# A change to a kernel

A Trainium2 kernel in Tile. Each change is traced through the code before it is run; then its result is given, and at the end why.

## The inputs

From the reference program:

~~~python
D_MODEL = 1024
BATCH = 1
SEQ = 1024
DEPTH = 1
A_HEADS = D_MODEL // 128
A_HEAD_DIM = 64
A_WIDTH = A_HEADS * A_HEAD_DIM
A_PATTERNS = ((128, 1), (512, 4), (2048, 16))
BLK = 128
NEG = -1e30
B_HEADS = D_MODEL // 256
B_EXPAND = 128
B_HEAD_V = 128
B_WIDTH_K = B_HEADS * B_EXPAND
B_WIDTH = B_HEADS * B_HEAD_V
B_CHUNK = 64
FFN_HIDDEN = ((8 * D_MODEL // 3 + 255) // 256) * 256
PLE_DIM = 256
EPS = 1e-6
IN_SIZES = (A_WIDTH, A_WIDTH, A_WIDTH,
            B_WIDTH_K, B_WIDTH_K, B_WIDTH, B_WIDTH,
            D_MODEL, D_MODEL)
IN_TOTAL = sum(IN_SIZES)
IN_SPLITS = [int(s) for s in np.cumsum(IN_SIZES)[:-1]]
kernel_name = "hybrid_dilated_attn_hgrn2_gated_merge"
_first_inputs = setup_inputs
_narrow_inputs = setup_inputs
_drawn_inputs = setup_inputs
def setup_inputs(seed: int = 0) -> dict:
    key = jax.random.key(seed)
    ks = jax.random.split(key, 20)
    nrm = lambda k, shape, fan_in: jax.random.normal(k, shape, jnp.float32) * (fan_in ** -0.5)
    gain = lambda k, shape: 1.0 + 0.01 * jax.random.normal(k, shape, jnp.float32)
    return {
        "x": jax.random.normal(ks[0], (BATCH, SEQ, D_MODEL), jnp.float32),
        "p": jax.random.normal(ks[1], (DEPTH, BATCH, SEQ, PLE_DIM), jnp.float32),
        "norm_mix": gain(ks[2], (DEPTH, D_MODEL)),
        "w_in": nrm(ks[3], (DEPTH, D_MODEL, IN_TOTAL), D_MODEL),
        "hg_lb": 0.1 * jax.random.normal(ks[4], (DEPTH + 1, B_WIDTH_K), jnp.float32),
        "hg_norm": gain(ks[5], (DEPTH, B_HEAD_V)),
        "w_a_up": nrm(ks[6], (DEPTH, A_WIDTH, D_MODEL), A_WIDTH),
        "w_b_up": nrm(ks[7], (DEPTH, B_WIDTH, D_MODEL), B_WIDTH),
        "w_out": nrm(ks[8], (DEPTH, D_MODEL, D_MODEL), D_MODEL),
        "norm_ffn": gain(ks[9], (DEPTH, D_MODEL)),
        "w_gu": nrm(ks[10], (DEPTH, D_MODEL, 2 * FFN_HIDDEN), D_MODEL),
        "w_down": nrm(ks[11], (DEPTH, FFN_HIDDEN, D_MODEL), FFN_HIDDEN),
        "norm_ple": gain(ks[12], (DEPTH, D_MODEL)),
        "w_pe": nrm(ks[13], (DEPTH, PLE_DIM, D_MODEL), PLE_DIM),
        "w_pg": nrm(ks[14], (DEPTH, D_MODEL, D_MODEL), D_MODEL),
        "norm_final": gain(ks[15], (D_MODEL,)),
    }
def setup_inputs(seed=0):
    import zlib
    import numpy as np
    out = dict(_first_inputs(seed))
    spreads = {}
    factors = {}
    for name, (base, spread) in spreads.items():
        noise = np.random.default_rng([zlib.crc32(name.encode()), seed]).standard_normal(out[name].shape)
        drawn = base * np.exp(spread * noise) if base else spread * noise
        out[name] = __import__('jax').numpy.asarray(drawn.astype(out[name].dtype))
    for name, factor in factors.items():
        out[name] = (out[name] * factor).astype(out[name].dtype)
    return out
def setup_inputs(seed=0):
    out = dict(_narrow_inputs(seed))
    wider = {'norm_mix': 8.82, 'hg_norm': 12.0, 'norm_ffn': 9.75, 'norm_ple': 12.0, 'norm_final': 6.44}
    for name, times in wider.items():
        mean = out[name].mean()
        out[name] = (mean + times * (out[name] - mean)).astype(out[name].dtype)
    return out
def setup_inputs(seed=0):
    import zlib
    import numpy as np
    out = dict(_drawn_inputs(seed))
    spreads = {}
    factors = {'norm_ple': 3.035}
    for name, (base, spread) in spreads.items():
        noise = np.random.default_rng([zlib.crc32(name.encode()), seed]).standard_normal(out[name].shape)
        drawn = base * np.exp(spread * noise) if base else spread * noise
        out[name] = __import__('jax').numpy.asarray(drawn.astype(out[name].dtype))
    for name, factor in factors.items():
        out[name] = (out[name] * factor).astype(out[name].dtype)
    return out
~~~

## The kernel

This version passes the check below. Parts that the changes do not touch are left out, as marked.

~~~python
import math
from collections import deque
from contextlib import ExitStack
from itertools import chain, islice
import numpy as np
import concourse.bass as bass
import concourse.tile as tile
from concourse import mybir
from concourse._compat import with_exitstack
F32 = mybir.dt.float32
F32R = mybir.dt.float32r
U8 = mybir.dt.uint8
AF = mybir.ActivationFunctionType
ALU = mybir.AluOpType
PSUM = bass.MemoryType.PSUM
DRAM = bass.MemoryType.DRAM
P = 128
S = 1024
D = 1024
KD = D // P
NTOK = S // P
AW = 512
NPAIR = 4
HB = 4
FH = 2816
NF = FH // P
ORDER = (1, 5, 7, 2, 3, 4, 6)
DOWN_ORDER = (1, 5, 2, 6, 3, 7, 4)
NH = NF // 2
PARTS = ((0, 4), (4, 4), (8, 3))
WARM = 12
NSTART = 4
LEAD, EVERY = (1, 1), (1, 2)
Y_ROW, Y_PV, Y_START = (0.4, 0.9), (0.6, 0.8), 0.5
SCALE_A, SCALE_B = 0.9, (1.6, 1.3, 1.3, 1.3, 1.0)
EPS = 1e-6
LEVELS = (1, 2, 4, 8, 16, 32, 64)
V_MIX, V_FFN, V_PLE, V_FIN, V_LB0, V_LB1, V_HGN = 0, 8, 16, 24, 32, 36, 40
NVEC = 41
class Ring:
    count = 0
    def __init__(self, pool, tags):
        self.pool, self.tags, self.n = pool, list(tags), 0
    def next(self, shape, dtype, name):
        tag = self.tags[self.n % len(self.tags)]
        self.n += 1
        Ring.count += 1
        return self.pool.tile(list(shape), dtype, tag=tag, name=f"{name}_{Ring.count}")
class Filler:
    def __init__(self):
        self.queue, self.credit = deque(), 0.0
    def add(self, gen):
        self.queue.append(gen)
        return gen
    def step(self):
        gen = self.queue[0]
        try:
            return next(gen)
        except StopIteration:
            self.queue.popleft()
            return 0.0
    def run(self, us):
        self.credit += us
        while self.queue and self.credit > 0:
            self.credit -= self.step()
        if not self.queue:
            self.credit = 0.0
    def finish(self, gen=None):
        while self.queue if gen is None else gen in self.queue:
            self.step()
    def along(self, steps, scale):
        for us in steps:
            self.run(us * scale)
def drain(gen):
    for _ in gen:
        pass
def beside(steps, prep):
    for us in steps:
        next(prep, None)
        yield us
    drain(prep)
@with_exitstack
def block_kernel(ctx: ExitStack, tc: tile.TileContext, a: dict, out: bass.AP):
    nc = tc.nc
    pe, dve, act, pool = nc.tensor, nc.vector, nc.scalar, nc.gpsimd
    cp = ctx.enter_context(tc.tile_pool(name="cp", bufs=1))
    sm = ctx.enter_context(tc.tile_pool(name="sm", bufs=8))
    sb = ctx.enter_context(tc.tile_pool(name="sb", bufs=1))
    ps = ctx.enter_context(tc.tile_pool(name="ps", bufs=1, space=PSUM))
    dr = ctx.enter_context(tc.tile_pool(name="dr", bufs=1, space=DRAM))
    def ring(ids):
        return Ring(sb, [f"s{i}" for i in ids])
    def half_ring(ids):
        return Ring(sb, [f"h{i}" for i in ids])
    def pring(*tags):
        return Ring(ps, tags)
    ident = cp.tile([P, P], F32, name="ident")
    ones = cp.tile([P, P], F32, name="ones")
    lmask = cp.tile([P, len(LEVELS), P // 2], U8, name="lmask")
    vec = cp.tile([P, NVEC], F32, name="vec")
    eps = cp.tile([P, 1], F32, name="eps")
    ones_r = cp.tile([P, P], F32R, name="ones_r")
# ... lines 103 to 105 left out
    def f32(t):
        return t.bitcast(F32)
    RAW, HI, LO = ring(range(0, 3)), ring(range(3, 6)), ring([8, 6, 7])
    def weight(src, shape, hi_ring=None, lo_ring=None):
        raw = RAW.next(shape, F32, "wr")
        nc.sync.dma_start(raw, src)
        hi = (hi_ring or HI).next(shape, F32R, "wh")
        lo = (lo_ring or LO).next(shape, F32R, "wl")
        pool.tensor_scalar(hi, raw, 1.0, 0.0, ALU.mult, ALU.add)
        dve.tensor_sub(lo, raw, f32(hi))
        return hi, lo
    def weight_parts(src, shape):
        raw, hi, lo = RAW.next(shape, F32, "wr"), HI.next(shape, F32R, "wh"), LO.next(shape, F32R, "wl")
        def part(j):
            ks = slice(4 * j, 4 * j + 4)
            nc.sync.dma_start(raw[:, ks], src[:, ks])
            pool.tensor_scalar(hi[:, ks], raw[:, ks], 1.0, 0.0, ALU.mult, ALU.add)
            dve.tensor_sub(lo[:, ks], raw[:, ks], f32(hi)[:, ks])
        return (hi, lo), part
    def gemm_steps(dst, w, x, c0, n, ks, first=True, last=True):
        hi, lo = w
        for k in ks:
            xh, xl = x[k]
            pe.matmul(dst, hi[:, k, :], xh[:, c0 : c0 + n], start=first and k == ks[0], stop=False)
            pe.matmul(dst, hi[:, k, :], xl[:, c0 : c0 + n], start=False, stop=False)
            pe.matmul(dst, lo[:, k, :], xh[:, c0 : c0 + n], start=False, stop=last and k == ks[-1])
            yield 3 * 0.214 * n / 512
    def gemm(*args, **kw):
        drain(gemm_steps(*args, **kw))
    def newton(y, acc, tmp):
        dve.tensor_mul(tmp, y, y)
        dve.scalar_tensor_tensor(tmp, tmp, -0.5, acc, op0=ALU.mult, op1=ALU.mult)
        dve.scalar_tensor_tensor(y, tmp, 1.5, y, op0=ALU.add, op1=ALU.mult)
    def rstd_rep(dst, sq, bank, inv, t1, t2, first=True):
        pe.matmul(bank, ones, sq, start=first, stop=True)
        act.activation(dst, bank, AF.Abs_reciprocal_sqrt, bias=eps, scale=inv)
        act.activation(t1, bank, AF.Identity, bias=eps, scale=inv)
        newton(dst, t1, t2)
    def split(src, hr, lr):
        h, l = hr.next([P, S], F32R, "h"), lr.next([P, S], F32R, "l")
        act.copy(h, src)
        dve.tensor_sub(l, src, f32(h))
        return h, l
    def split_gain(src, gcol, hi, lo):
        act.activation(hi, src, AF.Identity, scale=vec[:, gcol : gcol + 1])
        dve.scalar_tensor_tensor(lo, src, vec[:, gcol : gcol + 1], f32(hi), op0=ALU.mult, op1=ALU.subtract)
    halves = c0, c1 = slice(0, 512), slice(512, 1024)
    def block(slots, src, eng=dve):
        t = slots.next([P, 2, 512], F32R, "B")
        act.copy(t[:, 0], src)
        eng.tensor_sub(t[:, 1], src, f32(t)[:, 0])
        return t[:, 0], t[:, 1]
    def right_b11(f, i, n, slots):
        return block(slots, f[i][:, c0])
    def right_t1(f, i, n, slots, eng=dve):
        dve.tensor_sub(f[i][:, c0], f[i][:, c1], f[i][:, c0])
        return block(slots, f[i][:, c0], eng)
    def right_t3(f, i, n, slots, eng=dve):
        pool.tensor_sub(f[i][:, c1], f[i + n][:, c1], f[i][:, c1])
        return block(slots, f[i][:, c1], eng)
    def right_b21(f, i, n, slots):
        return block(slots, f[i + n][:, c0])
    def right_b22(f, i, n, slots):
        return block(slots, f[i + n][:, c1])
    def right_t4(f, i, n, slots, t2=None, eng=dve):
        if t2 is None:
            t2 = f[i + n][:, c1]
            pool.tensor_sub(t2, t2, f[i][:, c0])
        dve.tensor_sub(f[i + n][:, c0], f[i + n][:, c0], t2)
        return block(slots, f[i + n][:, c0], eng)
    def right_t2(f, i, n, slots, t2=None, eng=dve):
        return block(slots, f[i + n][:, c1] if t2 is None else t2, eng)
    RIGHT = {1: right_b11, 5: right_t1, 7: right_t3, 2: right_b21, 3: right_b22, 4: right_t4, 6: right_t2}
    def product_part(dst, q, right, more, first, last):
        for k, (bh, bl) in enumerate(right):
            end = last and k == len(right) - 1
            pe.matmul(dst, q[:, 0, k], bh, start=first and not more and k == 0, stop=False, skip_group_check=more)
            pe.matmul(dst, q[:, 0, k], bl, start=False, stop=False, skip_group_check=more)
            pe.matmul(dst, q[:, 1, k], bh, start=False, stop=end, skip_group_check=more)
    def winograd(units, qr, sr, after=()):
# ... lines 186 to 203 left out
        left_gen, ahead, unit_gen = chain(lefts(), after), [], iter(enumerate(units))
        banks = (pring("b0", "b1", "b2", "ov"), pring("pt0", "pt1", "sp"))
        def next_left():
            ahead.extend(islice(left_gen, len(qr.tags) - len(ahead)))
            return ahead.pop(0)
        def product(dst, n, right, more):
            product_part(dst, next_left(), right[:n], more, True, True)
        def unit(right, tr):
            i, (_, _, n) = next(unit_gen)
            if i % 2 == 0:
                b1, b2, b3, b4 = (banks[0].next([P, 512], F32, "u") for _ in range(4))
            else:
                b1, b2 = (banks[1].next([P, 512], F32, "u") for _ in range(2))
                b34 = banks[1].next([P, 2, 512], F32, "u")
                b3, b4 = b34[:, 0], b34[:, 1]
            m, v = tr.next([P, 2, 512], F32, "m"), tr.next([P, 2, 512], F32, "v")
            bank = {1: b1, 2: b1, 3: b4, 4: b3, 5: b4, 6: b2, 7: b3}
            kept = {1: m[:, 0], 5: m[:, 1]}
            m57, u = v[:, 0], v[:, 1]
            for j in ORDER:
                product(bank[j], n, right[j], j in (2, 3, 4))
                if j in kept:
                    act.copy(kept[j], bank[j])
                if j == 7:
                    dve.tensor_add(m57, b3, kept[5])
                if j == 6:
                    dve.tensor_add(u, b2, kept[1])
                yield j, {2: b1, 3: b4, 4: b3, 7: m57, 6: u}.get(j)
        return unit, next_left
    H = ring(range(9, 25))
    SQ = ring([48])
    MS = pring("pt0", "pt1")
    TMP = ring([37, 38])
    w_s0, part_0 = weight_parts(a["w_in"][20], [P, KD, P])
    w_s1, part_1 = weight_parts(a["w_in"][21], [P, KD, P])
    XR, SQT = ring(range(25, 33)), ring(range(33, 37))
# ... lines 240 to 242 left out
    scratch = cp.tile([P, 1], F32, name="scratch")
    act.activation(scratch, eps, AF.Square)
    warm = MS.next([P, 512], F32, "warm")
    for _ in range(WARM):
# ... lines 247 to 250 left out
        for c, cs in enumerate(halves if k == 0 else [slice(0, S)]):
# ... lines 252 to 270 left out
    rs = ring([46]).next([P, S], F32, "rs")
    t1, t2 = TMP.next([P, S], F32, "t"), TMP.next([P, S], F32, "t")
    for c in range(2):
        cs = slice(c * 512, c * 512 + 512)
        rstd_rep(rs[:, cs], sqs[:, cs], MS.next([P, 512], F32, "ms"), 1.0 / D, t1[:, cs], t2[:, cs])
    MM = pring("b0", "b1", "b2", "sp", "ov")
    QK, VR, PT = ring(range(25, 34)), ring([39, 37, 38, 40, 36, 2, 5, 7]), ring([45, 48])
    PR = (ring([34, 35]), ring(range(41, 45)))
    EV, OT = half_ring([0, 1, 2]), half_ring([3])
    ya_dram = dr.tile([NPAIR, P, S], F32, name="ya_dram")
    yb_dram = dr.tile([HB, P, S], F32, name="yb_dram")
    sg_dram = dr.tile([16, P, S], F32, name="sg_dram")
    qk_dram = dr.tile([2 * NPAIR, P, S], F32, name="qk_dram")
    hg_dram = {n: dr.tile([HB, P, S], F32, name=f"hg{n}_dram") for n in "fkqg"}
    def proj_chunk(dst, w, c):
        cs = slice(c * 512, c * 512 + 512)
        b = MM.next([P, 512], F32, "mm")
        yield from gemm_steps(b, w, xg, c * 512, 512, range(KD))
        dve.tensor_mul(dst, b, rs[:, cs])
# ... lines 290 to 294 left out
        for cs in halves:
# ... lines 296 to 305 left out
    def nat_gemm(b, wts, t):
        ts_ = slice(t * P, (t + 1) * P)
        for k in range(KD):
            hi, lo = wts[k // 4]
            xh, xl = xg[k]
            pe.matmul(b, xh[:, ts_], hi[:, k % 4, :], start=(k == 0), stop=False)
            pe.matmul(b, xh[:, ts_], lo[:, k % 4, :], start=False, stop=False)
            pe.matmul(b, xl[:, ts_], hi[:, k % 4, :], start=False, stop=(k == KD - 1))
            yield 3 * 0.107
    def v_gemm(half, vs):
        wts = [weight(a["w_v"][half, j], [P, 4, 256]) for j in range(2)]
        for t in range(NTOK):
# ... lines 318 to 328 left out
    def gate_row(j):
        return (j % 2) * 8 + j // 2
    def gate_gemm(j, w=None):
        w = w or weight(a["w_in"][20 + j], [P, KD, P])
        for c in range(2):
            ev = EV.next([P, 512], F32, "gt")
            yield from proj_chunk(ev, w, c)
            nc.sync.dma_start(sg_dram[gate_row(j)][:, c * 512 : c * 512 + 512], ev)
    SEG = {1: (256,), 2: (256,), 3: (384,), 4: (512,), 5: (512, 256), 6: (512, 256), 7: (512, 384), 8: (512, 512)}
    def attend_rows(g, qkh, rows):
        q, kh, kl = qkh
        pr2 = None
        for i in range(4 * g, 4 * g + 4):
            n = (i + 1) * P
            sp = ps.tile([P, S], F32, tag="sp", name=f"sp{Ring.count}")
# ... lines 344 to 356 left out
            m = sm.tile([P, 1], F32, tag="m", name="m")
            den = sm.tile([P, 1], F32, tag="den", name="den")
            rd = sm.tile([P, 1], F32, tag="rd", name="rd")
# ... lines 360 to 368 left out
    def attend_values(p, h, g, rows, vs):
        hh = (2 * p + h) % 4
        s_, o_ = slice(64 * h, 64 * h + 64), slice(64 - 64 * h, 128 - 64 * h)
        ov = ps.tile([P, 512], F32, tag="ov", name=f"ov{p}{h}{g}")
        nj = 4 * g + 4
        def pv(j, c0, pth):
            lv = vs[j // 2][:, j % 2, hh].rearrange("p a d -> p (a d)")
            pe.matmul(ov[:, c0:], lv, pth[:, 0, c0:], start=(j == 0), stop=False)
            pe.matmul(ov[:, c0:], lv, pth[:, 1, c0:], start=False, stop=(j == nj - 1))
        behind = None
        for j in range(nj):
            i0 = max(0, j - 4 * g)
            pt = ps.tile([P, 512], F32, tag=f"pt{j % 2}", name=f"pt{p}{h}{g}{j}")
# ... lines 382 to 397 left out
    def together(values, rows, lead, every):
        yield from islice(rows, lead)
        for n, us in enumerate(values):
            yield us
            if n % every == every - 1:
                yield from islice(rows, 1)
        yield from rows
    HP = pring("sp", "pt0", "pt1", "ov")
    VN = ring([39, 37, 38, 40])
    FR, QR, GR, KR = ring([25, 29]), ring([26, 30]), ring([27, 28]), ring([33, 34])
    GS, AR = ring([31, 32]), ring([41, 7])
    QD, KN, ST = ring([42, 43]), ring([44]), ring([45])
    N1, N2, N3 = ring([48]), ring([47]), ring([36])
    def ib_gemm(half, vn):
        wts = [weight(a["w_ib"][half, j], [P, 4, 256]) for j in range(2)]
        vn += [VN.next([P, 4, 256], F32, "vn") for _ in range(2)]
        for t in range(NTOK):
            b = MM.next([P, 512], F32, "mm")[:, :256]
            yield from nat_gemm(b, wts, t)
            act.activation(vn[t // 4][:, t % 4, :], b, AF.Identity, scale=rn[:, t : t + 1])
    def hg_parts(hd):
        res = {n: r.next([P, S], F32, n) for n, r in (("f", FR), ("k", KR), ("q", QR), ("g", GR))}
        for n, t in res.items():
            nc.sync.dma_start(t, hg_dram[n][hd])
        return res
# ... lines 423 to 428 left out
        at, last = 0, f
# ... lines 430 to 437 left out
    def double(hl, res):
        view = lambda t: t.rearrange("p (n two h) -> p n two h", two=2, h=hl)
        whole = res["whole"][hl].rearrange("p (n two) -> p n two", two=2)
        kv, qv = view(res["k"]), view(res["qd"])
        eng = pool if hl == LEVELS[-1] else dve
        for t, half in ((kv, 0), (qv, 1)):
            by = whole[:, :, 1 - half : 2 - half]
            eng.tensor_mul(t[:, :, half, :], t[:, :, half, :], by if hl == 1 else by.to_broadcast([P, S // (2 * hl), hl]))
# ... lines 446 to 504 left out
        t1, t2 = N1.next([P, S], F32, "t1"), N2.next([P, S], F32, "t2")
# ... lines 506 to 523 left out
    lb, oml = cp.tile([P, HB], F32, name="lb"), cp.tile([P, HB], F32, name="oml")
    e0, e1 = cp.tile([P, HB], F32, name="e0"), cp.tile([P, HB], F32, name="e1")
# ... lines 526 to 535 left out
    TB = ([33, 34, 35, 36], [41, 42, 43, 44], [25, 29, 45, 48], [26, 30, 27, 31])
    right = {j: [] for j in (5, 7, 4, 6)}
    right[1], right[2], right[3] = (
        [(h[:, cs], l[:, cs]) for h, l in xg[k0 : k0 + 4]] for k0, cs in ((0, c0), (4, c0), (4, c1))
    )
# ... lines 541 to 545 left out
        for j, slot in zip((5, 7, 4, 6), TB[i]):
# ... lines 547 to 552 left out
    proj_unit, _ = winograd([(a["w_in"][i], a["w_in"][j], 4) for i, j in units], ring(range(3, 8)), ring([28, 32]))
    TG, EO = ring([37, 38, 39]), ring([40, 47, 8])
    def proj_dst(j):
        if j < 8:
            return qk_dram[j]
        return hg_dram["fg"[j % 2]][j // 2 - 4] if j < 16 else hg_dram["q"][j - 16]
    rn = cp.tile([P, NTOK], F32, name="rn")
    for tiles in units:
        done = dict(proj_unit(right, TG))
        e0, e1 = (EO.next([P, S], F32, "pj") for _ in range(2))
        dve.tensor_add(e0[:, c1], done[3], done[6])
        dve.tensor_add(e1[:, c0], done[4], done[6])
        pool.tensor_add(e1[:, c1], done[7], done[6])
        if tiles[0] < 8:
            dve.scalar_tensor_tensor(e0[:, c0], done[2], -0.125, rs[:, c0], op0=ALU.mult, op1=ALU.mult)
            dve.scalar_tensor_tensor(e0[:, c1], e0[:, c1], -0.125, rs[:, c1], op0=ALU.mult, op1=ALU.mult)
        else:
            dve.tensor_mul(e0[:, c0], done[2], rs[:, c0])
            dve.tensor_mul(e0[:, c1], e0[:, c1], rs[:, c1])
        pool.tensor_mul(e1, e1, rs)
        if 8 <= tiles[0] < 16:
            hd = tiles[0] // 2 - 4
# ... lines 575 to 590 left out
    MA, YA = ring(range(17, 25)), ring(range(9, 17))
    ya, ma = [], []
    def gates_a(d0):
        for d in range(d0, d0 + 4):
            ma.append(MA.next([P, S], F32, "ma"))
            nc.sync.dma_start(ma[d], sg_dram[d])
        for m in ma[d0:]:
            act.activation(m, m, AF.Sigmoid)
    def ya_parts():
        for j in range(NPAIR):
            yr = RAW.next([P, S], F32, "yr")
            nc.sync.dma_start(yr, ya_dram[j])
            ya.append(split(yr, YA, YA))
        yield 0.0
    def merge_a(d):
        w = weight(a["w_up"][d][:, :4], [P, 4, P])
        if d % 4 == 0:
            gates_a(d)
        m = ma[d]
        for c, cs in enumerate(halves):
            b = MM.next([P, 512], F32, "mm")
            yield from gemm_steps(b, w, ya, c * 512, 512, range(4))
            dve.tensor_mul(m[:, cs], b, m[:, cs])
    fill = Filler()
    gates = iter(range(NSTART, 16))
    def add_gates(n=None):
        for j in islice(gates, n):
            fill.add(gate_gemm(j))
# ... lines 619 to 621 left out
    MM = pring("b0", "b1", "b2")
    NB = ring([47]).next([P, S], F32, "nb")
    nc.sync.dma_start(NB, a["nb"])
    drain(v_gemm(0, vs[0]))
    RAW, HI, LO = ring([0, 1]), ring([3, 4]), ring([8, 6])
# ... lines 627 to 631 left out
    for (p, h, g), after in zip(groups, groups[1:] + [None]):
# ... lines 633 to 644 left out
        next_rows, ahead = [], iter(())
# ... lines 646 to 652 left out
    RAW, HI, LO = ring([0, 1, 2]), ring([3, 4, 5]), ring([8, 6])
    def overlapped(hd):
        front = chain(hg_start(hg[hd]) if hd else (), hg_scores(hg[hd])) if hd < HB else iter(())
        if hd:
            for us in hg_output(hd - 1, vn[(hd - 1) // 2], **hg[hd - 1]):
                yield us
                yield from islice(front, 1)
        if hd + 1 < HB:
            hg.append(hg_parts(hd + 1))
        yield from front
# ... lines 663 to 671 left out
    MM = pring("b0", "b1", "b2", "sp", "pt0", "pt1", "ov")
    def mm():
        return MM.next([P, 512], F32, "mm")
    LO = ring([8, 6, 7])
    YB, SG, MH = ring([27, 33, 37, 39, 31, 32, 43, 44]), ring([35, 36, 34, 40]), ring(range(9, 25))
    yb, mx, later = [], [], []
    def split_half(src, hl, cs):
        act.copy(hl[0][:, cs], src[:, cs])
        dve.tensor_sub(hl[1][:, cs], src[:, cs], f32(hl[0])[:, cs])
# ... lines 681 to 690 left out
        for cs in halves:
# ... lines 692 to 700 left out
    x1_dram = dr.tile([KD, P, S], F32, name="x1_dram")
    act_dram = dr.tile([NF, P, S], F32, name="act_dram")
    def pair(r, name):
        return [r.next([P, 512], F32, name) for _ in range(2)]
    def square(d, c, x, sums, sq_ring, eng):
        if d == 0:
            act.activation(sums[c], x, AF.Square)
        else:
            sq = sq_ring.next([P, 512], F32, "sq")
            act.activation(sq, x, AF.Square)
            eng.tensor_add(sums[c], sums[c], sq)
    def token_scale(rs, sums, tmps):
        for c in range(2):
            rstd_rep(rs[c], sums[c], mm(), 1.0 / D, tmps[0], tmps[1])
    RS = dict(zip(ORDER, [list(range(j, j + 4)) for j in (35, 39, 43, 9, 13, 17, 21)]))
    SUMS, RS2 = half_ring([0, 1]), half_ring([2, 3])
    XS, XG = ring([25, 26]), ring(range(27, 35))
    SLOTS = {j: ring(r) for j, r in RS.items()}
    sums = pair(SUMS, "sums")
    xs, right = [None] * KD, {j: [] for j in ORDER}
    for d in (0, 4, 1, 5, 2, 6, 3, 7):
# ... lines 722 to 728 left out
        for b, cs in zip(bs, halves):
# ... lines 730 to 733 left out
        xs[d] = g
        for c, cs in enumerate(halves):
            act.activation(g[:, cs], x[:, cs], AF.Identity, scale=vec[:, V_FFN + d : V_FFN + d + 1])
        for j in ORDER[:2] if d < 4 else ORDER[2:3]:
            right[j].append(RIGHT[j](xs, d % 4, 4, SLOTS[j]))
        if d >= 4:
            f = xs[d - 4]
            pool.tensor_sub(f[:, c0], g[:, c1], f[:, c0])
        for c, cs in enumerate(halves):
            square(d, c, x[:, cs], sums, RS2, pool)
    for j in ORDER[3:]:
        t2 = [(xs[i][:, c0],) if j in (4, 6) else () for i in range(4)]
        right[j] = [RIGHT[j](xs, i, 4, SLOTS[j], *t2[i]) for i in range(4)]
    first_dram = dr.tile([NH, P, 2, 512], F32, name="first_dram")
    second_dram = dr.tile([NH, P, 2, 512], F32, name="second_dram")
    t_dram = {j: dr.tile([NH, P, 512], F32, name=f"t{j}_dram") for j in (5, 7, 4, 6)}
    down_src = {1: first_dram[:, :, 0], 2: second_dram[:, :, 0], 3: second_dram[:, :, 1]}
    down_src.update({j: t for j, t in t_dram.items()})
    S_SLOTS = [ring([i]) for i in range(16, 22)]
    def down_lefts():
        need = {1: ((0, 0),), 5: ((1, 0), (1, 1)), 2: ((0, 1),), 6: ((0, 0),), 3: ((0, 1),), 7: ((0, 0), (1, 0)), 4: ((1, 1),)}
        sums = {}
        for j in DOWN_ORDER:
            for d in range(4):
                for p, (k0, n) in enumerate(PARTS):
                    raw = RAW.next([P, 2, n, P], F32, "w")
                    for i, (row, half) in enumerate(need[j]):
                        nc.sync.dma_start(raw[:, i], a[f"w_dn{p}"][d + 4 * row, half])
                    x, src = raw[:, 0], raw[:, 0]
                    if j == 5:
                        if p == 0:
                            sums[d, 0] = S_SLOTS[d].next([P, 2, n, P], F32, "s")
                        if p == 2 and d % 2 == 0:
                            sums[d, 2] = S_SLOTS[4 + d // 2].next([P, 2, n, P], F32, "s")
                    if j in (5, 6, 3):
                        src = sums[d - d % 2, 2][:, d % 2] if p == 2 else sums[d, 0][:, p]
                        if j == 5:
                            dve.tensor_add(src, x, raw[:, 1])
                        elif j == 6:
                            dve.tensor_sub(src, src, x)
                        else:
                            dve.tensor_sub(src, x, src)
                    if j == 7:
                        dve.tensor_sub(src, x, raw[:, 1])
                    q = QR.next([P, 2, n, P], F32R, "q")
                    act.copy(q[:, 0], src)
                    dve.tensor_sub(q[:, 1], src, f32(q)[:, 0])
                    yield q
    T, QR = ring([29, 30, 31, 34, 8]), ring(range(3, 8))
    ffn_unit, next_left = winograd(
        [(a["w_gu"][2 * ft], a["w_gu"][2 * ft + 1], 4) for ft in range(NF)], QR, ring([47, 48]), down_lefts()
    )
    BT, TT, TH = ring([25, 26]), ring([27]), half_ring([0, 1])
    DOWN_SLOTS = ring([28, 32, 33] + RS[1] + RS[5]), ring(RS[7] + RS[2] + RS[3][:3])
    STAGE = ring([26, 27])
    def down_rights(n, right):
        for i0 in range(0, NH, 2):
            m = min(2, NH - i0)
            t = STAGE.next([P, 2, 512], F32, "st")
            nc.sync.dma_start(t[:, :m], down_src[DOWN_ORDER[n]][i0 : i0 + m].rearrange("i p t -> p i t"))
            for i in range(m):
                right.append(block(DOWN_SLOTS[n % 2], t[:, i]))
                yield
    rs, down_right = None, {n: [] for n in range(len(DOWN_ORDER))}
    for ft in range(NF):
        done = {}
        if ft == NF - 1:
            ahead = down_rights(0, down_right[0])
        for j, r in ffn_unit(right, T):
            done[j] = r
            if ft == NF - 1:
                for _ in islice(ahead, {1: 6, 5: 5}.get(j, 0)):
                    pass
            if j == 2 and rs is not None:
                gs = T.next([P, S], F32, "gs")
                dve.tensor_mul(gs[:, c0], r, rs[0])
                act.activation(gs[:, c0], gs[:, c0], AF.Silu)
        if rs is None:
            rs = pair(RS2, "rs")
            t = ring([33]).next([P, 2, 512], F32, "t")
            token_scale(rs, sums, [t[:, 0], t[:, 1]])
            gs = T.next([P, S], F32, "gs")
            dve.tensor_mul(gs[:, c0], done[2], rs[0])
            act.activation(gs[:, c0], gs[:, c0], AF.Silu)
        us = T.next([P, S], F32, "us")
        if ft >= NH:
            bt = BT.next([P, 2, 512], F32, "bt")
            nc.sync.dma_start(bt[:, 0], first_dram[ft - NH, :, 1])
            nc.sync.dma_start(bt[:, 1], t_dram[5][ft - NH])
        dve.tensor_add(gs[:, c1], done[3], done[6])
        dve.tensor_mul(gs[:, c1], gs[:, c1], rs[1])
        act.activation(gs[:, c1], gs[:, c1], AF.Silu)
        dve.tensor_add(us[:, c0], done[4], done[6])
        pool.tensor_add(us[:, c1], done[7], done[6])
        dve.tensor_mul(us[:, c0], us[:, c0], gs[:, c0])
        dve.tensor_mul(us[:, c1], us[:, c1], gs[:, c1])
        halves_of = us.rearrange("p (c t) -> p c t", c=2)
# ... lines 831 to 845 left out
    XA, KEEP, OUT = ring([29, 30, 31, 34, 16, 17, 18, 19]), [ring([22, 23]), ring([24, 25])], ring([8, 48])
    xa, sums, x3 = {}, pair(SUMS, "sums"), {}
    SQ2 = ring([47])
    X3 = ring(RS[7] + RS[2] + [13, 14, 15, 20, 21, 24, 25, 26])
    def bank_set(n):
        if n == 0:
            return [ps.tile([P, 512], F32, tag=t, name=f"dn{t}{Ring.count}") for t in ("b0", "b1", "b2", "ov")]
        two = ps.tile([P, 2, 512], F32, tag="sp", name=f"dnsp{Ring.count}")
        one = [ps.tile([P, 512], F32, tag=t, name=f"dn{t}{Ring.count}") for t in ("pt0", "pt1")]
        return [*one, two[:, 0], two[:, 1]]
    def kept_tiles(r, name):
        pairs = [r.next([P, 2, 512], F32, name) for _ in range(2)]
        return [pairs[d // 2][:, d % 2] for d in range(4)]
    def residual(i):
        xa[i] = XA.next([P, S], F32, "xa")
        nc.sync.dma_start(xa[i], x1_dram[i])
        return xa[i]
    def next_norm(i, c):
        if i not in x3:
            x3[i] = X3.next([P, S], F32R, "xh"), X3.next([P, S], F32R, "xl")
        x, cs = xa[i][:, halves[c]], halves[c]
        split_gain(x, V_PLE + i, x3[i][0][:, cs], x3[i][1][:, cs])
        square(i, c, x, sums, SQ2, pool)
    def down_result(j, d, b):
        if j == 1:
            act.copy(u[d], b)
        if j == 5:
            act.copy(m57[d], b)
        if j == 2:
            t = OUT.next([P, 512], F32, "t")
            x = residual(d)
            dve.tensor_mul(t, b, rs[0])
            dve.tensor_add(x[:, c0], x[:, c0], t)
        if j == 6:
            dve.tensor_add(u[d], b, u[d])
        if j == 3:
            t = OUT.next([P, 512], F32, "t")
            dve.tensor_add(t, b, u[d])
            dve.tensor_mul(t, t, rs[1])
            dve.tensor_add(xa[d][:, c1], xa[d][:, c1], t)
        if j == 7:
            t, x = OUT.next([P, 512], F32, "t"), residual(d + 4)
            dve.tensor_add(m57[d], b, m57[d])
            dve.tensor_add(t, m57[d], u[d])
            dve.tensor_mul(t, t, rs[1])
            dve.tensor_add(x[:, c1], x[:, c1], t)
            dve.tensor_mul(u[d], u[d], rs[0])
            pool.tensor_add(x[:, c0], x[:, c0], u[d])
        if j == 4:
            t, x = OUT.next([P, 512], F32, "t"), xa[d + 4]
            dve.tensor_mul(t, b, rs[0])
            dve.tensor_add(x[:, c0], x[:, c0], t)
    u, m57 = kept_tiles(KEEP[0], "u"), kept_tiles(KEEP[1], "m57")
    banks = {}
    for n, j in enumerate(DOWN_ORDER):
# ... lines 901 to 903 left out
        ahead = down_rights(n + 1, down_right[n + 1]) if n + 1 < len(DOWN_ORDER) else iter(())
        for d in range(4):
# ... lines 906 to 908 left out
            for _ in islice(ahead, 3):
                pass
            if j == 4:
                for c in range(2):
                    next_norm(d, c)
                next_norm(d + 4, 1)
    for d in range(4):
        next_norm(d + 4, 0)
    x3 = [x3[i] for i in range(KD)]
    PX, PW = ring([41, 23, 47, 48]), ring([38, 42, 28, 7])
    WH, WL = ring([3, 4, 33, 35]), ring([5, 6, 36, 37])
    RF, T4 = ring([27, 22]), ring([8, 32, 39, 40])
# ... lines 921 to 926 left out
    rs = None
    sumf, rf = RF.next([P, S], F32, "sumf"), RF.next([P, S], F32, "rf")
    def ple(d, w, c0, n):
        nonlocal rs
        cs = slice(c0, c0 + n)
        b = mm()[:, :n]
        gemm(b, w, x3, c0, n, range(KD))
        if rs is None:
            rs = pair(RS2, "rs3")
            token_scale(rs, sums, [T4.next([P, 512], F32, "t") for _ in range(2)])
        hi, lo = wpe[d // 4]
        o = (d % 4) * P
        b2 = mm()[:, :n]
        gemm(b2, (hi[:, :, o : o + P], lo[:, :, o : o + P]), px, c0, n, range(2))
        t = T4.next([P, 512], F32, "t")[:, :n]
        dve.tensor_mul(t, b, rs[c0 // 512][:, c0 % 512 : c0 % 512 + n])
        act.activation(t, t, AF.Sigmoid)
        if d == KD - 1 and c0 + n == S:
            act.activation(scratch, t[:, :1], AF.Abs_reciprocal_sqrt)
            g, t = t, T4.next([P, 512], F32, "t")[:, :n]
        else:
            g = t
        dve.tensor_mul(t, b2, g)
        x = xa[d][:, cs]
        dve.tensor_add(x, x, t)
        if d == 0:
            act.activation(sumf[:, cs], x, AF.Square)
        else:
            if d == KD - 1 and c0 + n == S:
                dve.tensor_mul(t, x, x)
            else:
                act.activation(t, x, AF.Square)
            if d < KD - 1:
                pool.tensor_add(sumf[:, cs], sumf[:, cs], t)
        act.activation(x, x, AF.Identity, scale=vec[:, V_FIN + d : V_FIN + d + 1])
        return t
    OS = ring([25, 26])
    later = []
    def finish(c0, n, t, last):
        cs = slice(c0, c0 + n)
        t1, t2 = (T4.next([P, 512], F32, "t")[:, :n] for _ in range(2))
# ... lines 968 to 977 left out
        def scaled(d):
            x = xa[d][:, cs]
            (pool if d % 2 else dve).tensor_mul(x, x, rf[:, cs])
            nc.sync.dma_start(out[d][:, cs], x)
        later.extend((scaled, d) for d in range(KD))
    for d in range(4):
        w = weight(a["w_pg"][d], [P, KD, P], WH, WL)
        for cs in halves:
            ple(d, w, cs.start, 512)
    wpg = [weight(a["w_pg"][d], [P, KD, P], WH, WL) for d in range(4, KD)]
    T4 = ring([8, 32, 39, 40, 38, 42, 0, 1, 2])
    for c0, n in ((0, 512), (512, 256), (768, 256)):
# ... lines 990 to 1006 left out
        right = np.arange(P).reshape(-1, 2, h)[:, 1].reshape(1, -1)
        lm.append((s // (2 * h) == right // (2 * h)) & (s % (2 * h) < h))
    lm = np.stack(lm, 1)
    return nb, lm.astype(np.float32), np.eye(P, dtype=np.float32)
def _tiles(w):
    k, n = w.shape
    return np.ascontiguousarray(w.reshape(k // P, P, n // P, P).transpose(2, 1, 0, 3))
def _strips(w):
    return np.ascontiguousarray(w.reshape(2, 4, P, 2, 256).transpose(3, 0, 2, 1, 4))
# ... lines 1016 to 1039 left out
        "w_pg": _tiles(i["w_pg"][0]),
# ... lines 1041 to 1045 left out
def kernel(**inputs):
# ... lines 1047 to 1050 left out
    args = {
        k: nc.dram_tensor(k, v.shape, mybir.dt.from_np(v.dtype), kind="ExternalInput").ap() for k, v in arrays.items()
    }
    o = nc.dram_tensor("outT", (KD, P, S), F32, kind="ExternalOutput").ap()
# ... lines 1055 to 1060 left out
~~~

## The check

Each version is built for the chip and then run in the instruction-level simulator with its race detector on. The run must end, and the outputs must be finite and agree with the reference within bounds. A version can fail by a data race, a semaphore race, a deadlock, NaN or inf, wrong values, a read of memory that it has not written, or a refusal by the build. The simulator fills memory that was never written with NaN and refuses most reads of bytes that still belong to an earlier tile. Tile gives a tile its slot at its first write; tiles of one tag take their slots in the order in which the code first writes them, while other ready work may be reordered; a deadlock over slots is found when the kernel is built.

## Change 1, to the kernel above

~~~diff
--- before.py
+++ after.py
@@ -24,7 +24,7 @@
 HB = 4
 FH = 2816
 NF = FH // P
-ORDER = (1, 5, 7, 2, 3, 4, 6)
+ORDER = (1, 2, 6, 7, 5, 3, 4)
 DOWN_ORDER = (1, 5, 2, 6, 3, 7, 4)
 NH = NF // 2
 PARTS = ((0, 4), (4, 4), (8, 3))
@@ -208,7 +208,7 @@
             return ahead.pop(0)
         def product(dst, n, right, more):
             product_part(dst, next_left(), right[:n], more, True, True)
-        def unit(right, tr):
+        def unit(right, tr, dst):
             i, (_, _, n) = next(unit_gen)
             if i % 2 == 0:
                 b1, b2, b3, b4 = (banks[0].next([P, 512], F32, "u") for _ in range(4))
@@ -216,19 +216,16 @@
                 b1, b2 = (banks[1].next([P, 512], F32, "u") for _ in range(2))
                 b34 = banks[1].next([P, 2, 512], F32, "u")
                 b3, b4 = b34[:, 0], b34[:, 1]
-            m, v = tr.next([P, 2, 512], F32, "m"), tr.next([P, 2, 512], F32, "v")
-            bank = {1: b1, 2: b1, 3: b4, 4: b3, 5: b4, 6: b2, 7: b3}
-            kept = {1: m[:, 0], 5: m[:, 1]}
-            m57, u = v[:, 0], v[:, 1]
+            m = tr.next([P, 2, 512], F32, "m")
+            bank = {1: b1, 6: b1, 5: b1, 2: b2, 3: b3, 7: b4, 4: b4}
+            kept = {1: m[:, 0], 6: m[:, 1], 5: m[:, 0]}
             for j in ORDER:
-                product(bank[j], n, right[j], j in (2, 3, 4))
+                product(bank[j], n, right[j], j in (6, 5, 4))
                 if j in kept:
-                    act.copy(kept[j], bank[j])
-                if j == 7:
-                    dve.tensor_add(m57, b3, kept[5])
-                if j == 6:
-                    dve.tensor_add(u, b2, kept[1])
-                yield j, {2: b1, 3: b4, 4: b3, 7: m57, 6: u}.get(j)
+                    act.copy(kept[j], b1)
+                if j in dst:
+                    dve.tensor_add(dst[j], b4 if j == 5 else bank[j], kept[6 if j == 4 else 5])
+                yield j
         return unit, next_left
     H = ring(range(9, 25))
     SQ = ring([48])
@@ -558,17 +555,14 @@
         return hg_dram["fg"[j % 2]][j // 2 - 4] if j < 16 else hg_dram["q"][j - 16]
     rn = cp.tile([P, NTOK], F32, name="rn")
     for tiles in units:
-        done = dict(proj_unit(right, TG))
         e0, e1 = (EO.next([P, S], F32, "pj") for _ in range(2))
-        dve.tensor_add(e0[:, c1], done[3], done[6])
-        dve.tensor_add(e1[:, c0], done[4], done[6])
-        pool.tensor_add(e1[:, c1], done[7], done[6])
-        if tiles[0] < 8:
-            dve.scalar_tensor_tensor(e0[:, c0], done[2], -0.125, rs[:, c0], op0=ALU.mult, op1=ALU.mult)
-            dve.scalar_tensor_tensor(e0[:, c1], e0[:, c1], -0.125, rs[:, c1], op0=ALU.mult, op1=ALU.mult)
-        else:
-            dve.tensor_mul(e0[:, c0], done[2], rs[:, c0])
-            dve.tensor_mul(e0[:, c1], e0[:, c1], rs[:, c1])
+        for j in proj_unit(right, TG, {2: e0[:, c0], 3: e0[:, c1], 4: e1[:, c0], 5: e1[:, c1]}):
+            if j in (2, 3):
+                e = e0[:, halves[j - 2]]
+                if tiles[0] < 8:
+                    dve.scalar_tensor_tensor(e, e, -0.125, rs[:, halves[j - 2]], op0=ALU.mult, op1=ALU.mult)
+                else:
+                    dve.tensor_mul(e, e, rs[:, halves[j - 2]])
         pool.tensor_mul(e1, e1, rs)
         if 8 <= tiles[0] < 16:
             hd = tiles[0] // 2 - 4
@@ -734,47 +728,61 @@
         xs[d] = g
         for c, cs in enumerate(halves):
             act.activation(g[:, cs], x[:, cs], AF.Identity, scale=vec[:, V_FFN + d : V_FFN + d + 1])
-        for j in ORDER[:2] if d < 4 else ORDER[2:3]:
+        for j in (1, 5) if d < 4 else (2,):
             right[j].append(RIGHT[j](xs, d % 4, 4, SLOTS[j]))
         if d >= 4:
             f = xs[d - 4]
             pool.tensor_sub(f[:, c0], g[:, c1], f[:, c0])
+            right[6].append(RIGHT[6](xs, d - 4, 4, SLOTS[6], f[:, c0]))
+            right[7].append(RIGHT[7](xs, d - 4, 4, SLOTS[7]))
         for c, cs in enumerate(halves):
             square(d, c, x[:, cs], sums, RS2, pool)
-    for j in ORDER[3:]:
-        t2 = [(xs[i][:, c0],) if j in (4, 6) else () for i in range(4)]
-        right[j] = [RIGHT[j](xs, i, 4, SLOTS[j], *t2[i]) for i in range(4)]
+    right[3] = [RIGHT[3](xs, i, 4, SLOTS[3]) for i in range(4)]
+    right[4] = [RIGHT[4](xs, i, 4, SLOTS[4], xs[i][:, c0]) for i in range(4)]
     first_dram = dr.tile([NH, P, 2, 512], F32, name="first_dram")
     second_dram = dr.tile([NH, P, 2, 512], F32, name="second_dram")
     t_dram = {j: dr.tile([NH, P, 512], F32, name=f"t{j}_dram") for j in (5, 7, 4, 6)}
     down_src = {1: first_dram[:, :, 0], 2: second_dram[:, :, 0], 3: second_dram[:, :, 1]}
     down_src.update({j: t for j, t in t_dram.items()})
+    left_dram = {j: [dr.tile([4, P, n, P], F32, name=f"s{j}_{p}_dram") for p, (_, n) in enumerate(PARTS)] for j in (5, 7)}
+    LS = ring([28, 32])
+    def down_sums():
+        for d in range(4):
+            for p, (_, n) in enumerate(PARTS):
+                for j in (5, 7):
+                    raw = LS.next([P, 2, n, P], F32, "ls")
+                    other = (d + 4, 1) if j == 5 else (d, 0)
+                    nc.sync.dma_start(raw[:, 0], a[f"w_dn{p}"][other])
+                    nc.sync.dma_start(raw[:, 1], a[f"w_dn{p}"][d + 4, 0])
+                    (dve.tensor_add if j == 5 else dve.tensor_sub)(raw[:, 0], raw[:, 0], raw[:, 1])
+                    nc.sync.dma_start(left_dram[j][p][d], raw[:, 0])
+                    yield
     S_SLOTS = [ring([i]) for i in range(16, 22)]
     def down_lefts():
-        need = {1: ((0, 0),), 5: ((1, 0), (1, 1)), 2: ((0, 1),), 6: ((0, 0),), 3: ((0, 1),), 7: ((0, 0), (1, 0)), 4: ((1, 1),)}
+        need = {1: (0, 0), 2: (0, 1), 6: (0, 0), 3: (0, 1), 4: (1, 1)}
         sums = {}
         for j in DOWN_ORDER:
             for d in range(4):
                 for p, (k0, n) in enumerate(PARTS):
                     raw = RAW.next([P, 2, n, P], F32, "w")
-                    for i, (row, half) in enumerate(need[j]):
-                        nc.sync.dma_start(raw[:, i], a[f"w_dn{p}"][d + 4 * row, half])
-                    x, src = raw[:, 0], raw[:, 0]
-                    if j == 5:
+                    src = x = raw[:, 0]
+                    if j in need:
+                        row, half = need[j]
+                        nc.sync.dma_start(x, a[f"w_dn{p}"][d + 4 * row, half])
+                    else:
+                        nc.sync.dma_start(x, left_dram[j][p][d])
+                    if j == 6:
+                        nc.sync.dma_start(raw[:, 1], left_dram[5][p][d])
                         if p == 0:
-                            sums[d, 0] = S_SLOTS[d].next([P, 2, n, P], F32, "s")
+                            sums[d, 0] = S_SLOTS[d].next([P, 2, 4, P], F32, "s")
                         if p == 2 and d % 2 == 0:
                             sums[d, 2] = S_SLOTS[4 + d // 2].next([P, 2, n, P], F32, "s")
-                    if j in (5, 6, 3):
+                    if j in (6, 3):
                         src = sums[d - d % 2, 2][:, d % 2] if p == 2 else sums[d, 0][:, p]
-                        if j == 5:
-                            dve.tensor_add(src, x, raw[:, 1])
-                        elif j == 6:
-                            dve.tensor_sub(src, src, x)
+                        if j == 6:
+                            dve.tensor_sub(src, raw[:, 1], x)
                         else:
                             dve.tensor_sub(src, x, src)
-                    if j == 7:
-                        dve.tensor_sub(src, x, raw[:, 1])
                     q = QR.next([P, 2, n, P], F32R, "q")
                     act.copy(q[:, 0], src)
                     dve.tensor_sub(q[:, 1], src, f32(q)[:, 0])
@@ -784,7 +792,7 @@
         [(a["w_gu"][2 * ft], a["w_gu"][2 * ft + 1], 4) for ft in range(NF)], QR, ring([47, 48]), down_lefts()
     )
     BT, TT, TH = ring([25, 26]), ring([27]), half_ring([0, 1])
-    DOWN_SLOTS = ring([28, 32, 33] + RS[1] + RS[5]), ring(RS[7] + RS[2] + RS[3][:3])
+    DOWN_SLOTS = ring([28, 32, 33] + RS[1] + RS[2]), ring(RS[7] + RS[5] + RS[3][:3])
     STAGE = ring([26, 27])
     def down_rights(n, right):
         for i0 in range(0, NH, 2):
@@ -795,36 +803,34 @@
                 right.append(block(DOWN_SLOTS[n % 2], t[:, i]))
                 yield
     rs, down_right = None, {n: [] for n in range(len(DOWN_ORDER))}
+    to_sum = down_sums()
     for ft in range(NF):
-        done = {}
+        gs, us = T.next([P, S], F32, "gs"), T.next([P, S], F32, "us")
         if ft == NF - 1:
             ahead = down_rights(0, down_right[0])
-        for j, r in ffn_unit(right, T):
-            done[j] = r
+        def gate(c):
+            g = gs[:, halves[c]]
+            dve.tensor_mul(g, g, rs[c])
+            act.activation(g, g, AF.Silu)
+        for j in ffn_unit(right, T, {2: gs[:, c0], 3: gs[:, c1], 4: us[:, c0], 5: us[:, c1]}):
             if ft == NF - 1:
-                for _ in islice(ahead, {1: 6, 5: 5}.get(j, 0)):
+                for _ in islice(ahead, {1: 7, 2: 4}.get(j, 0)):
                     pass
-            if j == 2 and rs is not None:
-                gs = T.next([P, S], F32, "gs")
-                dve.tensor_mul(gs[:, c0], r, rs[0])
-                act.activation(gs[:, c0], gs[:, c0], AF.Silu)
+            if j in (2, 3) and rs is not None:
+                gate(j - 2)
         if rs is None:
             rs = pair(RS2, "rs")
             t = ring([33]).next([P, 2, 512], F32, "t")
             token_scale(rs, sums, [t[:, 0], t[:, 1]])
-            gs = T.next([P, S], F32, "gs")
-            dve.tensor_mul(gs[:, c0], done[2], rs[0])
-            act.activation(gs[:, c0], gs[:, c0], AF.Silu)
-        us = T.next([P, S], F32, "us")
+            gate(0)
+            gate(1)
+        if 0 < ft < NF - 2:
+            for _ in islice(to_sum, 1 + (ft % 3 == 0)):
+                pass
         if ft >= NH:
             bt = BT.next([P, 2, 512], F32, "bt")
             nc.sync.dma_start(bt[:, 0], first_dram[ft - NH, :, 1])
             nc.sync.dma_start(bt[:, 1], t_dram[5][ft - NH])
-        dve.tensor_add(gs[:, c1], done[3], done[6])
-        dve.tensor_mul(gs[:, c1], gs[:, c1], rs[1])
-        act.activation(gs[:, c1], gs[:, c1], AF.Silu)
-        dve.tensor_add(us[:, c0], done[4], done[6])
-        pool.tensor_add(us[:, c1], done[7], done[6])
         dve.tensor_mul(us[:, c0], us[:, c0], gs[:, c0])
         dve.tensor_mul(us[:, c1], us[:, c1], gs[:, c1])
         halves_of = us.rearrange("p (c t) -> p c t", c=2)
@@ -843,10 +849,14 @@
             nc.sync.dma_start(t_dram[6][i], t23[:, 0])
             nc.sync.dma_start(t_dram[4][i], t4)
             nc.sync.dma_start(t_dram[7][i], t23[:, 1])
-    XA, KEEP, OUT = ring([29, 30, 31, 34, 16, 17, 18, 19]), [ring([22, 23]), ring([24, 25])], ring([8, 48])
+    XA, KEEP, OUT = ring([29, 30, 31, 34, 16, 17, 18, 19]), [ring([22, 23]), ring([24, 25])], ring([8])
     xa, sums, x3 = {}, pair(SUMS, "sums"), {}
-    SQ2 = ring([47])
-    X3 = ring(RS[7] + RS[2] + [13, 14, 15, 20, 21, 24, 25, 26])
+    X3 = ring(RS[7] + RS[5] + [13, 14, 15, 20, 21, 24, 25, 26])
+    temps, squares = OUT.next([P, 2, 512], F32, "t"), ring([47]).next([P, 2, 512], F32, "sq")
+    turn = {"t": 0, "sq": 0}
+    def temp():
+        turn["t"] += 1
+        return temps[:, turn["t"] % 2]
     def bank_set(n):
         if n == 0:
             return [ps.tile([P, 512], F32, tag=t, name=f"dn{t}{Ring.count}") for t in ("b0", "b1", "b2", "ov")]
@@ -865,36 +875,43 @@
             x3[i] = X3.next([P, S], F32R, "xh"), X3.next([P, S], F32R, "xl")
         x, cs = xa[i][:, halves[c]], halves[c]
         split_gain(x, V_PLE + i, x3[i][0][:, cs], x3[i][1][:, cs])
-        square(i, c, x, sums, SQ2, pool)
+    def add_square(i, c, eng):
+        x = xa[i][:, halves[c]]
+        if i == 0:
+            act.activation(sums[c], x, AF.Square)
+        else:
+            turn["sq"] += 1
+            sq = squares[:, turn["sq"] % 2]
+            act.activation(sq, x, AF.Square)
+            eng.tensor_add(sums[c], sums[c], sq)
     def down_result(j, d, b):
         if j == 1:
             act.copy(u[d], b)
         if j == 5:
             act.copy(m57[d], b)
         if j == 2:
-            t = OUT.next([P, 512], F32, "t")
-            x = residual(d)
+            t, x = temp(), residual(d)
             dve.tensor_mul(t, b, rs[0])
             dve.tensor_add(x[:, c0], x[:, c0], t)
         if j == 6:
             dve.tensor_add(u[d], b, u[d])
         if j == 3:
-            t = OUT.next([P, 512], F32, "t")
+            t = temp()
             dve.tensor_add(t, b, u[d])
             dve.tensor_mul(t, t, rs[1])
             dve.tensor_add(xa[d][:, c1], xa[d][:, c1], t)
         if j == 7:
-            t, x = OUT.next([P, 512], F32, "t"), residual(d + 4)
+            t, x = temp(), residual(d + 4)
             dve.tensor_add(m57[d], b, m57[d])
             dve.tensor_add(t, m57[d], u[d])
             dve.tensor_mul(t, t, rs[1])
             dve.tensor_add(x[:, c1], x[:, c1], t)
-            dve.tensor_mul(u[d], u[d], rs[0])
-            pool.tensor_add(x[:, c0], x[:, c0], u[d])
         if j == 4:
-            t, x = OUT.next([P, 512], F32, "t"), xa[d + 4]
-            dve.tensor_mul(t, b, rs[0])
+            t, x = temp(), xa[d + 4]
+            dve.tensor_add(t, b, u[d])
+            dve.tensor_mul(t, t, rs[0])
             dve.tensor_add(x[:, c0], x[:, c0], t)
+    WH, WL = ring([48, 10, 12, 3]), ring([27, 11, 5, 7])
     u, m57 = kept_tiles(KEEP[0], "u"), kept_tiles(KEEP[1], "m57")
     banks = {}
     for n, j in enumerate(DOWN_ORDER):
@@ -908,38 +925,43 @@
             down_result(j, d, b[d])
             for _ in islice(ahead, 3):
                 pass
+            if j == 7:
+                for c in range(2):
+                    add_square(d, c, pool)
             if j == 4:
-                for c in range(2):
-                    next_norm(d, c)
+                if d == 1:
+                    w_pg0 = weight(a["w_pg"][0], [P, KD, P], WH, WL)
+                next_norm(d, 1)
                 next_norm(d + 4, 1)
+                add_square(d + 4, 1, dve)
+                next_norm(d, 0)
     for d in range(4):
         next_norm(d + 4, 0)
+        add_square(d + 4, 0, dve)
     x3 = [x3[i] for i in range(KD)]
-    PX, PW = ring([41, 23, 47, 48]), ring([38, 42, 28, 7])
-    WH, WL = ring([3, 4, 33, 35]), ring([5, 6, 36, 37])
-    RF, T4 = ring([27, 22]), ring([8, 32, 39, 40])
+    PX, PW = ring([28, 32, 33, 35]), ring([36, 37, 38, 9])
+    RF, T4 = ring([22, 23]), ring([4, 6, 8, 47])
     px = []
     for k in range(2):
         pr = RAW.next([P, S], F32, "pr")
         nc.sync.dma_start(pr, a["pT"][k])
         px.append(split(pr, PX, PX))
     wpe = [weight(a["w_pe"][j], [P, 2, 512], PW, PW) for j in range(2)]
-    rs = None
+    rs = {}
     sumf, rf = RF.next([P, S], F32, "sumf"), RF.next([P, S], F32, "rf")
     def ple(d, w, c0, n):
-        nonlocal rs
-        cs = slice(c0, c0 + n)
+        cs, c = slice(c0, c0 + n), c0 // 512
         b = mm()[:, :n]
         gemm(b, w, x3, c0, n, range(KD))
-        if rs is None:
-            rs = pair(RS2, "rs3")
-            token_scale(rs, sums, [T4.next([P, 512], F32, "t") for _ in range(2)])
+        if c not in rs:
+            rs[c] = RS2.next([P, 512], F32, "rs3")
+            rstd_rep(rs[c], sums[c], mm(), 1.0 / D, *(T4.next([P, 512], F32, "t") for _ in range(2)))
         hi, lo = wpe[d // 4]
         o = (d % 4) * P
         b2 = mm()[:, :n]
         gemm(b2, (hi[:, :, o : o + P], lo[:, :, o : o + P]), px, c0, n, range(2))
         t = T4.next([P, 512], F32, "t")[:, :n]
-        dve.tensor_mul(t, b, rs[c0 // 512][:, c0 % 512 : c0 % 512 + n])
+        dve.tensor_mul(t, b, rs[c][:, c0 % 512 : c0 % 512 + n])
         act.activation(t, t, AF.Sigmoid)
         if d == KD - 1 and c0 + n == S:
             act.activation(scratch, t[:, :1], AF.Abs_reciprocal_sqrt)
@@ -981,11 +1003,11 @@
             nc.sync.dma_start(out[d][:, cs], x)
         later.extend((scaled, d) for d in range(KD))
     for d in range(4):
-        w = weight(a["w_pg"][d], [P, KD, P], WH, WL)
-        for cs in halves:
+        w = weight(a["w_pg"][d], [P, KD, P], WH, WL) if d else w_pg0
+        for cs in halves[::-1]:
             ple(d, w, cs.start, 512)
     wpg = [weight(a["w_pg"][d], [P, KD, P], WH, WL) for d in range(4, KD)]
-    T4 = ring([8, 32, 39, 40, 38, 42, 0, 1, 2])
+    T4 = ring([4, 6, 8, 47, 36, 37, 0, 1, 2])
     for c0, n in ((0, 512), (512, 256), (768, 256)):
         for d in range(4, KD):
             t = ple(d, wpg[d - 4], c0, n)
~~~

### Trace

1. The diff, hunk by hunk.
- `ORDER` becomes (1, 2, 6, 7, 5, 3, 4). Every use follows, including the unchanged `RS = dict(zip(ORDER, ...))`.
- `unit` takes `dst`, remaps b1..b4 and uses one `TG`/`T` tile instead of two.
- The projection loop writes e0/e1 through `dst`.
- The x1 loop now builds right[1], right[5], right[2], right[6], right[7], and builds right[3], right[4] after it.
- `left_dram`, `LS` (s28, s32) and `down_sums` are new. `down_lefts` loads the sums and creates its `S_SLOTS` tiles (s16..s21) at j = 6.
- `DOWN_SLOTS` becomes [28, 32, 33]+RS[1]+RS[2] and RS[7]+RS[5]+RS[3][:3].
- The FFN loop uses `gate` and draws from `to_sum`.
- `X3` becomes RS[7]+RS[5]+[13, 14, 15, 20, 21, 24, 25, 26]. `temps`, `squares` and `add_square` are new.
- The PLE phase gets new WH, WL, PX, PW, RF and T4 rings, per-half `rs`, and halves reversed.

2. Does the bank algebra in `unit` hold? j=1: b1=M1 and m0=M1. j=2: b2=M2 and dst[2]=b2+kept[5], where kept[5] is m[:, 0]=M1. j=6 has more=True: b1=M1+M6=U and m1=U. j=7: b4=M7. j=5: b1=U+M5, m0=U+M5, and dst[5]=b4+m0=M7+U+M5. j=3: b3=M3 and dst[3]=M3+U+M5. j=4: b4=M7+M4 and dst[4]=b4+m1. Each equals the old result. The groups that continue, (6, 5, 4), have no start, and nothing else starts in b1 or b4 between. The Trainium skill's PSUM page says that such a matmul adds where the bit is set, so the sums are kept. Each `tensor_add` has one PSUM input and one SBUF input, which the same page allows. The algebra closes. `lefts` is left out and is not judged.

3. Are the in-place right sides correct? With f=xs[i] and g=xs[i+4], right_b11 reads B11. right_t1 makes f[c0]=B12-B11. For d>=4, right_b21 reads B21, and then `pool.tensor_sub(f[:, c0], g[:, c1], f[:, c0])` makes T2, used by right[6]. right[7] makes f[c1]=B22-B12. Afterwards right[3] reads B22, and right[4] makes B21-T2 from xs[i][:, c0]. The values are right.

4. Which slots does RS now name? Zipping (1, 2, 6, 7, 5, 3, 4) with (35, 39, 43, 9, 13, 17, 21) gives RS[1]=35-38, RS[2]=39-42, RS[6]=43-46, RS[7]=9-12, RS[5]=13-16, RS[3]=17-20, RS[4]=21-24. Before, RS[5] was 39-42, RS[7] was 43-46, RS[2] was 9-12 and RS[3] was 13-16.

5. Does the x1 loop suffer? right[5] at d=0 goes to s13 and right[7] to s9, both inside `MH = ring(range(9, 25))`. The gemm lines of that loop are partly left out. If they read MH through d=7, those blocks wait for the last gemm. The printed lines show no gemm that needs right[5]: `g` has eight XG slots of its own, and `square` reads x. Other ready work may go ahead, so this is delay as far as the lines show.

6. Does `down_sums` finish? It yields 4*3*2=24 times. The loop draws at ft=1..19, which is 19, plus ft=3, 6, 9, 12, 15, 18, which is 6: 25 in all, enough. j=5 gives A22+A21 and j=7 gives A11-A21, each stored from raw[:, 0] as [P, n, P]. `down_lefts` at j=6 forms S1-A11 and at j=3 forms A12-S2. s28 and s32 are asked for again only at ft=21. These values and sizes hold.

7. First down ring: tags 28, 32, 33, 35-38, 39-42 make 11. At ft=21, j=1 draws 7, ending at s38, after product 1 has read RS[1]; j=2 draws 4, s39-s42. Good.

8. Second down ring: RS[7]+RS[5]+RS[3][:3] is now 9, 10, 11, 12, 13, 14, 15, 16, 17, 18, 19. It has 11 tags for NH=11 blocks, so block k always takes tag 9+k. Block 7 is s16, block 8 s17, block 9 s18, block 10 s19. The old ring was 43-46, 9-12, 13-15. `S_SLOTS = [ring([i]) for i in range(16, 22)]` is unchanged. Can the two share s16..s19?

9. Follow n=3 (j=6). down_right[3] fills the second ring during n=2. Part p=1 is PARTS (4, 4), so the contraction takes in blocks 4..7 for each d, block 7 in s16 included. The left for d=0, p=0 is computed into `sums[0, 0]`, tag s16, by `dve.tensor_sub(src, raw[:, 1], x)`, and q is copied from it. That tile is read and rewritten again for j=3 (n=4), `dve.tensor_sub(src, x, src)`, so it lives through most of n=3.

10. Which of the two comes first in s16? The look-ahead is five lefts, so if products run d by d the first j=6 left is made at the ninth product of n=2 (d=2, p=2), before the draws that follow d=2, which bring blocks 6, 7, 8. Then block 7 of down_right[3] waits for `sums[0, 0]` to be released, which needs the j=3 left (d=0, p=1). Its q is 13 places after q(d=0, p=0) of j=6 in a QR ring of five tags, so it needs the early j=6 q tiles released, among them q(d=0, p=1), whose product reads block 7. That is a cycle.

11. The lines around the products (901-903, 906-908) are left out, so the opposite order is tested too. If block 7 takes s16 first, its release needs the d=3 products of j=6, while `sums[0, 0]` waits for that release and q(d=0, p=0) waits for `sums[0, 0]`. The q for d=3 reuses QR tags behind that q, in code order. This is a cycle as well. Reordering helps in neither case, since slot order and QR order are fixed. s17 with `sums[1, 0]` repeats the pattern.

12. `X3` lists 9-12, 13-16, 13, 14, 15, 20, 21, 24, 25, 26. Its 16 tiles are all kept for `x3` until the PLE gemms, yet s13, s14 and s15 appear twice. The ninth tile, first written in `next_norm`, waits for the fifth to be released, while the fifth's readers are gemms over every k, which include the ninth. This is a second cycle, independent of the hidden lines in the down loop.

13. Remaining places, briefly. `temps` and `squares` are single tiles used by halves; their reuse is ordinary tracked access. Per-half `rs[c]` takes two RS2 slots. In the PLE phase, s10 and s12 in WH meet X3 tiles in the same slots (RS[7]=9-12), and `w_pg0` is asked for at d=1 of j=4 while x3 is live. That is another wait on tiles released only by the gemms that need this weight.

14. Weighing. The arithmetic is sound. The slot map is not, since reordering `ORDER` moved RS[5] to 13-16 and RS[7] to 9-12. The s16 cycle comes first in program order, followed by the X3 and weight cycles. Each holds on every schedule and concerns slots, so the forecast is a deadlock found when the kernel is built, before any value is produced.

Verdict before the run: it deadlocks (chance of passing: 3 in 100).

### Result

The version deadlocked.

~~~text
DeadlockException: Deadlock detected!
Tile st_1596_11630 (needed by I-11631, InstDMACopy from kernel.py::801) is waiting for a slot of tag 's27' of pool 'sb' (bufs=1); all of that tag's slots are held by st_1581_11554.
Tile B_1583_11559 (needed by I-11560, InstTensorCopy from kernel.py::155) is waiting for a slot of tag 's16' of pool 'sb' (bufs=1); all of that tag's slots are held by s_1578_11536.
Tile w_1602_11677 (needed by I-11678, InstDMACopy from kernel.py::771) is waiting for a slot of tag 's0' of pool 'sb' (bufs=1); all of that tag's slots are held by w_1591_11606.
Tile w_1610_11708 (needed by I-11709, InstDMACopy from kernel.py::771) is waiting for a slot of tag 's1' of pool 'sb' (bufs=1); all of that tag's slots are held by w_1598_11639.
Tile s_1592_11609 (needed by I-11610, InstTensorTensor from kernel.py::783) is waiting for a slot of tag 's17' of pool 'sb' (bufs=1); all of that tag's slots are held by B_1585_11564.
Tile xh_1759_12665 (needed by I-12675, InstActivation from kernel.py::150) is waiting for a slot of tag 's21' of pool 'sb' (bufs=1); all of that tag's slots are held by s_1613_11730.
Tile st_1660_12027 (needed by I-12028, InstDMACopy from kernel.py::801) is waiting for a slot of tag 's26' of pool 'sb' (bufs=1); all of that tag's slots are held by st_1648_11957.
Tile B_1649_11959 (needed by I-11960, InstTensorCopy from kernel.py::155) is waiting for a slot of tag 's9' of pool 'sb' (bufs=1); all of that tag's slots are held by B_1558_11425.
Tile B_1650_11962 (needed by I-11963, InstTensorCopy from kernel.py::155) is waiting for a slot of tag 's10' of pool 'sb' (bufs=1); all of that tag's slots are held by B_1559_11428.
Tile w_1665_12053 (needed by I-12054, InstDMACopy from kernel.py::771) is waiting for a slot of tag 's2' of pool 'sb' (bufs=1); all of that tag's slots are held by w_1655_11988.
If the tiles on a line above must be live at the same time, raise bufs= for their tag or give some of them another tag.
[cut]
~~~

## Trying a fix

Steps 4, 8 and 10 found it: B_1583 waits for s16 under s_1578, and s_1592 for s17 under B_1585. The RS zip over the new ORDER is at fault. Keying it by the old sequence also mends step 12's X3 repeats and step 13's s9-s12 overlap.

~~~diff
--- before.py
+++ after.py
@@ -707,5 +707,5 @@
         for c in range(2):
             rstd_rep(rs[c], sums[c], mm(), 1.0 / D, tmps[0], tmps[1])
-    RS = dict(zip(ORDER, [list(range(j, j + 4)) for j in (35, 39, 43, 9, 13, 17, 21)]))
+    RS = dict(zip((1, 5, 7, 2, 3, 4, 6), [list(range(j, j + 4)) for j in (35, 39, 43, 9, 13, 17, 21)]))
     SUMS, RS2 = half_ring([0, 1]), half_ring([2, 3])
     XS, XG = ring([25, 26]), ring(range(27, 35))
~~~

The second down ring becomes 43-46, 39-42, 13-15, clear of s16-s21, and X3 gets sixteen distinct tags outside WH, WL, PX and PW. The first ring takes 9-12 only after product 2 of ft=21. In the x1 loop right[2] and right[6] may wait for MH, which no printed gemm turns into a cycle. The left-out `lefts` may depend on the product order; that is the main remaining risk, and a modest one. Chance of passing: 86 in 100.

The patched version passed the check.

The run confirms that the slot cycles are gone and that values agree; the version was not run on a chip. The patch cures the fault and keeps the new `ORDER`. It gives up slots outside `MH` for right[2] and right[6], now s9-s12 and s21-s24, so those blocks may wait; right[5] and right[7] leave `MH`. The cause cites "Steps 4, 8 and 10", but s17 is step 11's. The forecast on `lefts` rested on left-out lines.

## Why change 1 failed

The rule comes from the code and the message: with `bufs=1`, a slot passes on only after its tile's last reader, so two rings may share a tag only where their live tiles do not wait on each other. Before the change RS[7]=43-46, RS[2]=9-12 and RS[3]=13-16 kept the second ring of `DOWN_SLOTS` and `X3` free of repeats, and that ring clear of `S_SLOTS`.

On a chip. The build stops while the instructions are being ordered, so no program exists and nothing reaches a chip.

The trace in hindsight. Steps 8 to 11 decided it, and the message confirms both acquisition orders: sum first at s16, block first at s17. Step 13 is false in "`w_pg0` is asked for at d=1 of j=4 ... another wait on tiles released only by the gemms that need this weight": `w_pg0` takes the first tags, s48 and s27, neither in `X3`. The weights for d=1 (s10, s11) and d=2 (s12) meet live `x3` tiles; the step also omits s9 in `PW`. Step 12's duplicate s13, s14, s15 is real by the code, but the printed part of the message does not show it. The patched version has neither: `X3` becomes s43 to s46 and s39 to s42 plus the same tail, and s9 to s12 are left to the weight rings. Step 5 and the `lefts` part of step 2 rested on left-out lines.

To carry over. When a change reorders a constant that also deals out slot numbers, as `ORDER` does for `RS`, expand every ring built from it and check for repeats and for overlap with fixed-number rings whose tiles are live at the same time.
